# A change to a kernel

A Trainium2 kernel in Tile for eight cores. Each change is traced through the code before it is run; then its result is given, and at the end why.

## The inputs

From the reference program:

~~~python
D_MODEL = 1024
BATCH = 1
SEQ = 512
DEPTH = 2
GRID_W = 64
N_MIXERS = 2
NA_HEADS = 16
NA_HEAD_DIM = D_MODEL // NA_HEADS
NA_ROWS_MAX = 8
NA_KW = 16
NA_QB = 16
NA_KC = NA_QB + NA_KW
NEG_INF = -1e30
RW_HEAD = 64
RW_HEADS = D_MODEL // RW_HEAD
RW_DECAY_LORA = max(32, int(round(1.8 * D_MODEL ** 0.5 / 32)) * 32)
RW_ICLR_LORA = max(32, int(round(1.8 * D_MODEL ** 0.5 / 32)) * 32)
RW_GATE_LORA = max(32, int(round(0.6 * D_MODEL ** 0.8 / 32)) * 32)
RW_GN_EPS = 64e-5
D_FF = 2816
LN_EPS = 1e-5
DN_ALPHA = (2 * DEPTH) ** 0.25
DN_BETA = (8 * DEPTH) ** -0.25
kernel_name = "hybrid_natten_rwkv7_macaron_deepnorm"
_drawn_inputs = setup_float32
def setup_float32(seed: int = 0) -> dict:
    key = jax.random.key(0)
    ks = iter(jax.random.split(key, 32))
    D, F = D_MODEL, D_FF
    n_a = (DEPTH + 1) // 2
    n_b = DEPTH // 2
    nrm = lambda shape, s: jax.random.normal(next(ks), shape, jnp.float32) * s
    return {
        'x': nrm((BATCH, SEQ, D), 1.0),
        'ffn_w_in': nrm((DEPTH, 2, D, 2 * F), D ** -0.5),
        'ffn_w_out': nrm((DEPTH, 2, F, D), F ** -0.5 * DN_BETA),
        'ln_g': 1.0 + nrm((DEPTH, 3, D), 0.02),
        'ln_b': nrm((DEPTH, 3, D), 0.02),
        'na_w_qkv': nrm((n_a, D, 3 * D), D ** -0.5),
        'na_b_qkv': nrm((n_a, 3 * D), 0.02),
        'na_rpb': nrm((n_a, NA_HEADS, 2 * NA_ROWS_MAX - 1, 2 * NA_KW - 1), 0.02),
        'na_w_o': nrm((n_a, D, D), D ** -0.5 * DN_BETA),
        'na_b_o': nrm((n_a, D), 0.02),
        'rw_mix': jax.random.uniform(next(ks), (n_b, 6, D), jnp.float32),
        'rw_w_rkv': nrm((n_b, 3, D, D), D ** -0.5),
        'rw_w0': jax.random.uniform(next(ks), (n_b, 2, D), jnp.float32, -6.0, 0.0),
        'rw_w1': nrm((n_b, 2, D, RW_DECAY_LORA), D ** -0.5),
        'rw_w2': nrm((n_b, 2, RW_DECAY_LORA, D), 0.5 * RW_DECAY_LORA ** -0.5),
        'rw_a0': nrm((n_b, 2, D), 0.1),
        'rw_a1': nrm((n_b, 2, D, RW_ICLR_LORA), D ** -0.5),
        'rw_a2': nrm((n_b, 2, RW_ICLR_LORA, D), 0.5 * RW_ICLR_LORA ** -0.5),
        'rw_g1': nrm((n_b, D, RW_GATE_LORA), D ** -0.5),
        'rw_g2': nrm((n_b, RW_GATE_LORA, D), RW_GATE_LORA ** -0.5),
        'rw_k_k': 0.85 + nrm((n_b, D), 0.02),
        'rw_k_a': 1.0 + nrm((n_b, D), 0.02),
        'rw_r_k': nrm((n_b, RW_HEADS, RW_HEAD), 0.1),
        'rw_lnx_g': 1.0 + nrm((n_b, D), 0.02),
        'rw_lnx_b': nrm((n_b, D), 0.02),
        'rw_w_out': nrm((n_b, D, D), D ** -0.5 * DN_BETA),
    }
def setup_float32(seed=0):
    import zlib
    import numpy as np
    out = dict(_drawn_inputs(seed))
    spreads = {}
    factors = {'na_b_qkv': 6.971,
     'na_rpb': 33.338,
     'na_b_o': 3.519,
     'rw_w1': 8.0,
     'rw_w2': 8.0,
     'rw_a0': 7.185,
     'rw_k_k': 64.0,
     'rw_k_a': 8.0,
     'rw_lnx_g': 28.653,
     'rw_lnx_b': 27.211}
    for name, (base, spread) in spreads.items():
        noise = np.random.default_rng([zlib.crc32(name.encode()), seed]).standard_normal(out[name].shape)
        drawn = base * np.exp(spread * noise) if base else spread * noise
        out[name] = __import__('jax').numpy.asarray(drawn.astype(out[name].dtype))
    for name, factor in factors.items():
        out[name] = (out[name] * factor).astype(out[name].dtype)
    return out
def setup_inputs():
    return {k: jnp.asarray(v).astype(jnp.bfloat16) for k, v in setup_float32(0).items()}
~~~

## The kernel

This version passes the check below. Parts that the changes do not touch are left out, as marked.

~~~python
import math
from concourse import mybir
import concourse.bass as bass
BF = mybir.dt.bfloat16
F32 = mybir.dt.float32
ACT = mybir.ActivationFunctionType
ALU = mybir.AluOpType
AX = mybir.AxisListType
C8 = ("core_a", "core_b", "hbm")
G8 = [list(range(8))]
ALPHA = 4 ** 0.25
LN_EPS = 1e-5
GN_EPS = 64e-5
DECAY_C = math.exp(-0.5)
NEG = -1e30
def input_shard_spec():
    return {
        "ffn_w_out": (None, None, C8, None),
        "na_rpb": (None, C8, None, None),
        "rw_w_rkv": (None, None, None, C8),
        "rw_w0": (None, None, C8),
        "rw_w2": (None, None, None, C8),
# ... lines 23 to 31 left out
FT = [(0, 128), (128, 128), (256, 96)]
def kernel(tc, ins, outs):
    nc = tc.nc
    out = outs[0]
    pid = nc.partition_id()
    with (
        tc.sbuf_pool(name="wt", bufs=1) as wp,
# ... lines 39 to 42 left out
    ):
        def bank(dt=F32, n=512):
            return pp.tile([128, n], dt, tag="ps", name="ps")
        flip = [0]
        def evac(o, i, eng=None):
            if eng is None:
                eng = "av"[flip[0] % 2]
                flip[0] += 1
            if eng == "v":
                nc.vector.tensor_copy(o, i)
            else:
                nc.scalar.copy(o, i)
        def open_pool(name, bufs):
            g = tc.sbuf_pool(name=name, bufs=bufs, reuse_waits="tile")
            return g, g.__enter__()
        def close_pool(g):
            g.__exit__(None, None, None)
        SYNC = mybir.DependencyInfo(mybir.DependencyClass.Sync, mybir.DependencyReason.DATA)
        def after_(i, after, why="order"):
            if after is not None:
                tc.add_manual_dep(i.ins, after.ins.name, SYNC, reason=why)
            return i
        def dma(o, i, after=None):
            return after_(nc.sync.dma_start(out=o, in_=i), after, "load order")
        wz = cp.tile([128, 512], BF, name="wz")
        nc.vector.memset(wz[:], 0.0)
        def warm(n, src=None):
            ps = bank()
            src = wz[:] if src is None else src
            for _ in range(n):
                nc.tensor.matmul(ps[:, 0:src.shape[-1]], wz[:, 0:128], src, start=True, stop=True)
        warm(6)
        ident_f = cp.tile([128, 128], F32, name="ident_f")
        nc.gpsimd.memset(ident_f[:], 1.0)
        nc.gpsimd.affine_select(ident_f[:], ident_f[:], pattern=[[-1, 128]], compare_op=ALU.is_equal,
                                fill=0.0, base=0, channel_multiplier=1)
        ident = cp.tile([128, 128], BF, name="ident")
        nc.gpsimd.tensor_copy(ident[:], ident_f[:])
        w_in, w_out = {}, {}
        def load_win(l, s, after=None):
            src = ins["ffn_w_in"][l, s]
            w_in[l, s] = []
            for q in range(4):
                t = wp.tile([128, 2, 2, 352], BF, name=f"win{l}{s}{q}", tag=f"win{q}", bufs=2)
                for u in range(2):
                    dma(t[:, :, u, :], src[q * 256:(q + 1) * 256, bass.ds(pid * 352 + u * 2816, 352)].rearrange("(j p) n -> p j n", p=128), after)
                w_in[l, s].append(t)
        def load_wout(l, s, after=None):
            t = wp.tile([128, 3, 1024], BF, name=f"wout{l}{s}", tag="wout", bufs=2)
            dma(t[:, 0:2, :], ins["ffn_w_out"][l, s, 0:256, :].rearrange("(m p) n -> p m n", p=128), after)
            dma(t[0:96, 2, :], ins["ffn_w_out"][l, s, 256:352, :], after)
            w_out[l, s] = t
# ... lines 95 to 98 left out
        for t in range(2):
            xt = xip.tile([128, 1024], BF, name=f"xin{t}")
# ... lines 101 to 104 left out
        for t in range(2, 4):
            xt = xip.tile([128, 1024], BF, name=f"xin{t}")
            dma(xt[:], ins["x"][0, t * 128:(t + 1) * 128, :])
            xin.append(xt)
        lnr = xip.tile([96, 128], BF, name="lnr")
        dma(lnr[0:48], ins["ln_g"].rearrange("a b (j p) -> (a b j) p", p=128))
        dma(lnr[48:96], ins["ln_b"].rearrange("a b (j p) -> (a b j) p", p=128))
        mxr = xip.tile([59, 128], BF, name="mxr")
        dma(mxr[0:48], ins["rw_mix"][0].rearrange("m (j p) -> (m j) p", p=128))
        dma(mxr[48:56], ins["na_b_o"][0].rearrange("(j p) -> j p", p=128))
        for u in range(3):
            dma(mxr[56 + u:57 + u], ins["na_b_qkv"][0, bass.ds(pid * 128 + u * 1024, 128)].rearrange("(o p) -> o p", o=1))
        rpb_row = cp.tile([1, 1008], BF, name="rpbrow")
        nc.gpsimd.memset(rpb_row[:], 0.0)
        rpb_d = nc.dram_tensor("rpb_pad", [1008], BF)
        vcr = cp.tile([9, 128], BF, name="vcr")
        def load_vcr(after):
            dma(vcr[0:2], ins["rw_w0"][0], after)
            dma(vcr[2:4], ins["rw_a0"][0], after)
            for i, nm in enumerate(["rw_k_k", "rw_k_a"]):
                dma(vcr[4 + i:5 + i], ins[nm][:, :], after)
            dma(vcr[6:7], ins["rw_r_k"].rearrange("a h n -> a (h n)"), after)
            for i, nm in enumerate(["rw_lnx_g", "rw_lnx_b"]):
                dma(vcr[7 + i:8 + i], ins[nm][:, :], after)
        def new_xg(h):
            return op1.tile([128, 8, 8, 32], BF, name=f"xg{h}", tag=f"xg{h}", bufs=1)
        xg = [new_xg(0), new_xg(1)]
        xo = op1.tile([128, 8, 2, 32], F32, name="xo")
        def x_half(h):
            for t in (2 * h, 2 * h + 1):
                ps = bank(BF, 1024)
                pv = ps[:].rearrange("p (j t) -> p j t", j=8)
                for j in range(8):
                    nc.tensor.transpose(pv[:, j, :], xin[t][:, j * 128:(j + 1) * 128], ident[:])
                r0 = (t % 2) * 4
                for jj in range(2):
                    evac(xg[h][:, r0:r0 + 4, jj * 4:jj * 4 + 4, :].rearrange("p r j t -> p j r t"),
                         ps[:].rearrange("p (j r t) -> p j r t", j=8, r=4)[:, jj * 4:jj * 4 + 4])
            nc.gpsimd.tensor_copy(xo[:, :, h, :], xg[h][:, bass.ds(pid, 1), :, :].rearrange("p o j t -> p (o j) t"))
        i025 = cp.tile([128, 128], BF, name="i025")
        nc.gpsimd.tensor_scalar(i025[:], ident_f[:], 0.25, None, op0=ALU.mult)
        ones_d = cp.tile([128, 128], BF, name="ones_d")
        nc.gpsimd.memset(ones_d[:], 1.0 / 1024)
        lnf = cp.tile([128, 2, 2, 3, 8], F32, name="lnf")
        mxf = cp.tile([128, 59], F32, name="mxf")
        vf = cp.tile([128, 9], F32, name="vf")
        def setup_rows():
            ps = bank(BF, 1024)
            nc.tensor.transpose(ps[:, 0:96], lnr[:], ident[0:96, 0:96])
            nc.tensor.transpose(ps[:, 128:187], mxr[:], ident[0:59, 0:59])
            nc.vector.tensor_copy(lnf[:].rearrange("p a b c j -> p (a b c j)"), ps[:, 0:96])
            nc.vector.tensor_copy(mxf[:], ps[:, 128:187])
        def setup_rows2():
            ps = bank(BF, 1024)
            nc.tensor.transpose(ps[:, 0:9], vcr[:], ident[0:9, 0:9])
            nc.vector.tensor_copy(vf[:], ps[:, 0:9])
        def rsqrt(v, shape, pool, nm):
            I32 = mybir.dt.int32
            y = pool.tile(shape, F32, name=nm + "y", tag=nm + "y")
            t = pool.tile(shape, F32, name=nm + "t", tag=nm + "t")
            nc.vector.tensor_scalar(y[:].bitcast(I32), v[:].bitcast(I32), -0.5, float(0x5F3759DF), op0=ALU.mult, op1=ALU.add)
            for _ in range(2):
                nc.vector.tensor_tensor(t[:], y[:], y[:], ALU.mult)
                nc.vector.scalar_tensor_tensor(t[:], t[:], -0.5, v[:], op0=ALU.mult, op1=ALU.mult)
                nc.vector.scalar_tensor_tensor(y[:], t[:], 1.5, y[:], op0=ALU.add, op1=ALU.mult)
            return y
        def ln_a(zps, h):
            z = ap.tile([128, 8, 32], F32, name="lnz", tag="lnz")
            nc.vector.scalar_tensor_tensor(z[:], xo[:, :, h, :], ALPHA, zps, op0=ALU.mult, op1=ALU.add)
            zz = ap.tile([128, 8, 2, 32], BF, name="lnzz", tag="lnzz")
            nc.scalar.activation(zz[:, :, 1, :], z[:], ACT.Square)
            nc.vector.tensor_copy(zz[:, :, 0, :], z[:])
            return z, zz
        def ln_b(l, s, state, h, xbf):
            with tc.high_priority(offset=150):
                return ln_b_(l, s, state, h, xbf)
        def ln_b_(l, s, state, h, xbf):
            T = 32
# ... lines 183 to 187 left out
            mu = ap.tile([128, T], F32, name="lnmu", tag="lnmu")
            m2 = ap.tile([128, T], F32, name="lnm2", tag="lnm2")
            v = ap.tile([128, T], F32, name="lnv", tag="lnv")
# ... lines 191 to 199 left out
            t = ap.tile([128, 8, T], F32, name="lnt", tag="lnt")
            nc.vector.tensor_tensor(t[:], z[:], rstd[:].rearrange("p (o t) -> p o t", o=1).to_broadcast([128, 8, T]), ALU.mult)
            nc.vector.tensor_tensor(xbf, t[:], bb, ALU.add)
            def update():
                b2 = lnb2[:] if (l, s) == (0, 0) else lnf[:, 1, l, s, :]
                nc.gpsimd.tensor_tensor(xr, t[:], b2.rearrange("p (j o) -> p j o", o=1).to_broadcast([128, 8, T]), ALU.add)
            return update
        def all_gather(dst, src):
            with tc.collective(replica_groups=G8, shared_outs=[dst], sems=1) as cc:
                inc = cc.remote_dma_broadcast_einops(dst, src, remote_sem=cc.sems[0], repeat="R p f -> S p R f")
                cc.wait_inc(cc.sems[0], inc, acquire=[dst])
        def all_to_all(dst, src):
            with tc.collective(replica_groups=G8, shared_outs=[dst], sems=1) as cc:
                inc = cc.remote_dma_broadcast_einops(dst, src, remote_sem=cc.sems[0], rearrange="R p S f -> S p R f")
                cc.wait_inc(cc.sems[0], inc, acquire=[dst])
        def gather_x(h, xbf):
            x = new_xg(h)
            all_gather(x[:].rearrange("p r j t -> p r (j t)"), xbf)
            return x
        fills = []
        def fill(n, after):
            for _ in range(min(n, len(fills))):
                after_(fills.pop(0)(), after)
        marks = {}
        class Ffn:
            def __init__(self, l, s, final=None):
                self.l, self.s, self.final = l, s, final
                self.hT, self.recv, self.st, self.xs = {}, {}, {}, [None, None]
            def mm(self, ps, m, u, j, h, x):
                f0, fn = FT[m]
                i = nc.tensor.matmul(ps[0:fn, u * 256:(u + 1) * 256].rearrange("p (r t) -> p r t", r=8),
                                     w_in[self.l, self.s][j // 2][:, j % 2, u, f0:f0 + fn], x[:, :, j, :], start=(j == 0), stop=(j == 7))
                marks.setdefault(("in", self.l, self.s, h), i)
                self.last = i
            def act(self, m, pg, pu, h):
                fn = FT[m][1]
                if m == 0:
                    self.hT[h] = fp.tile([128, 3, 256], BF, name="hT", tag="hT")
                th = fp.tile([128, 256], F32, name="th", tag="th")
                nc.scalar.activation(th[0:fn], pg[0:fn, 0:256], ACT.Tanh, scale=0.5)
                nc.vector.scalar_tensor_tensor(th[0:fn], th[0:fn], 1.0, pg[0:fn, 0:256], op0=ALU.add, op1=ALU.mult)
                nc.vector.tensor_tensor(self.hT[h][0:fn, m, :], th[0:fn], pu[0:fn, 256:512], ALU.mult)
                if (self.l, self.s) in ((0, 1), (1, 0)):
                    fill(4, self.last)
            def s1(self, h, x, ms=(0, 1, 2)):
                for m in ms:
                    ps = bank()
                    for u in range(2):
                        for j in range(8):
                            self.mm(ps, m, u, j, h, x)
                    self.act(m, ps, ps, h)
            def s1_first(self, x):
                pss = [[bank(), bank()] for m in range(3)]
                for q in range(4):
                    for m in range(3):
                        for u in range(2):
                            for j in (2 * q, 2 * q + 1):
                                self.mm(pss[m][u], m, u, j, 0, x)
                for m in range(3):
                    self.act(m, pss[m][0], pss[m][1], 0)
            def s2(self, h):
                wo, hT = w_out[self.l, self.s], self.hT[h]
                part = fp.tile([128, 8, 8, 32], BF, name="part", tag="part")
                for jp in range(4):
                    ps = bank()
                    for jj in range(2):
                        j = jp * 2 + jj
                        for m, (f0, fn) in enumerate(FT):
                            nc.tensor.matmul(ps[:, jj * 256:(jj + 1) * 256], wo[0:fn, m, j * 128:(j + 1) * 128],
                                             hT[0:fn, m, :], start=(m == 0), stop=(m == 2))
                    evac(part[:, :, jp * 2:jp * 2 + 2, :].rearrange("p s j t -> p j s t"),
                         ps[:].rearrange("p (j s t) -> p j s t", j=2, s=8))
                self.recv[h] = fp.tile([128, 8, 256], BF, name="recv", tag="recv")
                all_to_all(self.recv[h][:], part[:].rearrange("p s j t -> p s (j t)"))
                if h == 1:
                    warm(22, part[:, 7].rearrange("p j t -> p (j t)"))
            def s3a(self, h):
                zp = bank()
                for r in range(8):
                    i = nc.tensor.matmul(zp[:, 0:256], i025[:], self.recv[h][:, r, :], start=(r == 0), stop=(r == 7))
                    marks.setdefault(("sum", self.l, self.s, h), i)
                self.st[h] = ln_a(zp[:, 0:256].rearrange("p (j t) -> p j t", j=8), h)
            def s3b(self, h):
                l, s = self.l, self.s
                xbf = fp.tile([128, 8, 32], BF, name="xbf", tag="xbf") if (l, s) != (1, 0) else own[:, h]
                upd = ln_b(l, 0 if s == 0 else 2, self.st[h], h, xbf[:])
                if self.final is None:
                    self.xs[h] = gather_x(h, xbf[:].rearrange("p j t -> p (j t)"))
                    upd()
                    return
                ps = bank(BF, 1024)
                for j in range(8):
                    nc.tensor.transpose(ps[0:32, j * 128:(j + 1) * 128], xbf[:, j, :], ident[:])
                ot = self.final.tile([32, 1024], BF, name="ot", tag="ot", bufs=2)
                nc.scalar.copy(ot[:, 0:512], ps[0:32, 0:512])
                nc.vector.tensor_copy(ot[:, 512:1024], ps[0:32, 512:1024])
                og = self.final.tile([32, 8, 1024], BF, name="og", tag="og", bufs=2)
                all_gather(og[:], ot[:])
                nc.sync.dma_start(out=out[0, h * 256:(h + 1) * 256, :].rearrange("(r t) d -> t r d", r=8), in_=og[:])
        def own_a(wmat, orv, h, mark=None):
            zp = bank()
            for j in range(8):
                for r in range(8):
                    i = nc.tensor.matmul(zp[:, j * 32:(j + 1) * 32], wmat[:, r, j * 128:(j + 1) * 128], orv[:, r, :],
                                         start=(r == 0), stop=(r == 7))
                    marks.setdefault(mark, i)
            return ln_a(zp[:, 0:256].rearrange("p (j t) -> p j t", j=8), h)
        def own_b(l, st, h):
            xbf = fp.tile([128, 8, 32], BF, name="xbf", tag="xbf")
            upd = ln_b(l, 1, st, h, xbf[:])
            x = gather_x(h, xbf[:].rearrange("p j t -> p (j t)"))
            upd()
            return x
# ... lines 313 to 316 left out
        bqf = cp.tile([128, 3], F32, name="bqf")
        lnb2 = cp.tile([128, 8], F32, name="lnb2")
        msk = at1.tile([128, 4, 32], F32, name="msk")
        flip_id = at1.tile([128, 128], BF, name="flip_id")
        bt = at1.tile([128, 2, 4, 8, 32], BF, name="bt")
        def att_loads():
            dma(rpb_row[:, 32:32 + 930], ins["na_rpb"].rearrange("a h r c -> a (h r c)"))
            dma(rpb_d[:].rearrange("(o n) -> o n", o=1), rpb_row[:])
            for hf in range(2):
                t = at1.tile([128, 296], BF, name=f"rpbx{hf}")
                for h in range(2):
                    base = 32 + h * 465 + (4 - hf * 4) * 31 - 16
                    src = bass.AP(tensor=rpb_d, offset=base, ap=[[31, 4], [1, 16], [1, 272]])
                    dma(t[h * 64:h * 64 + 64, 0:272], src)
                rpb_x.append(t)
        def att_masks():
            ci = at1.tile([128, 1], mybir.dt.int32, name="ci")
            cif = at1.tile([128, 1], F32, name="cif")
            nc.gpsimd.iota(ci[:], pattern=[[0, 1]], base=0, channel_multiplier=1)
            nc.vector.tensor_scalar(ci[:], ci[:], 15, None, op0=ALU.bitwise_and)
            nc.vector.tensor_copy(cif[:], ci[:])
            nc.vector.tensor_scalar(cif[:], cif[:], -1.0, 15.0, op0=ALU.mult, op1=ALU.add)
            flips = []
            for e in range(2):
                f = at1.tile([128, 128], F32, name=f"flipf{e}")
                nc.gpsimd.memset(f[:], 1.0)
                nc.gpsimd.affine_select(f[:], f[:], pattern=[[1, 128]], compare_op=ALU.is_equal, fill=0.0, base=-63 - 128 * e, channel_multiplier=1)
                flips.append(f)
            nc.gpsimd.tensor_tensor(flip_id[:], flips[0][:], flips[1][:], ALU.add)
            ki = at1.tile([128, 32], mybir.dt.int32, name="ki")
            kf = at1.tile([128, 32], F32, name="kf")
            nc.gpsimd.iota(ki[:], pattern=[[1, 32]], base=0, channel_multiplier=0)
            nc.vector.tensor_copy(kf[:], ki[:])
            for n in range(4):
                qs = at1.tile([128, 1], F32, name=f"qs{n}")
                nc.vector.tensor_scalar(qs[:], cif[:], float(16 * n - 8), 0.0, op0=ALU.add, op1=ALU.max)
                nc.vector.tensor_scalar(qs[:], qs[:], 48.0, float(-KC0[n]), op0=ALU.min, op1=ALU.add)
                d = at1.tile([128, 32], F32, name=f"kd{n}")
                nc.vector.tensor_scalar(d[:], kf[:], qs[:], None, op0=ALU.subtract)
                m1 = at1.tile([128, 32], F32, name=f"km{n}")
                nc.vector.tensor_scalar(m1[:], d[:], 0.0, NEG, op0=ALU.is_lt, op1=ALU.mult)
                nc.vector.tensor_scalar(d[:], d[:], 15.5, NEG, op0=ALU.is_gt, op1=ALU.mult)
                nc.vector.tensor_tensor(msk[:, n, :], m1[:], d[:], ALU.add)
        def att_bias():
            nc.gpsimd.tensor_copy(bqf[:], mxf[:, 56:59])
            nc.gpsimd.tensor_scalar(bqf[:, 0:1], bqf[:, 0:1], 0.125, None, op0=ALU.mult)
            for n in range(4):
                off = KC0[n] - 16 * n + 16
                for hf in range(2):
                    src = bass.AP(tensor=rpb_x[hf][:].tensor, offset=rpb_x[hf][:, off:off + 1].offset, ap=[list(rpb_x[hf][:].ap[0]), [31, 8], [1, 32]])
                    after_(nc.vector.tensor_tensor(bt[:, hf, n], src, msk[:, n:n + 1, :].to_broadcast([128, 8, 32]), ALU.add), marks["sum", 0, 0, 1])
        qbd = at1.tile([128, 8, 2, 64], BF, name="qbd")
        kT = at1.tile([128, 512], BF, name="kT")
        vT = at1.tile([128, 4, 2, 4, 32], BF, name="vT")
        def att_qkv(h, x):
            if True:
                for u in (1, 2, 0):
                    ps = bank()
                    for j in range(8):
                        i = nc.tensor.matmul(ps[:, 0:256].rearrange("p (r t) -> p r t", r=8), w_qkv[:, j, u, :], x[:, :, j, :],
                                             start=(j == 0), stop=(j == 7))
                        marks.setdefault(("qkv", h), i)
                    if u == 0:
                        for e in range(2):
                            pe = slice(e * 64, e * 64 + 64)
                            nc.scalar.activation(qbd[pe, h * 4:h * 4 + 4, e, :].rearrange("p n (r c) -> p n r c", r=4),
                                                 ps[pe, 0:256].rearrange("p (r n c) -> p n r c", r=4, n=4), ACT.Identity,
                                                 bias=bqf[pe, 0:1], scale=0.125)
                    elif u == 1:
                        nc.vector.tensor_scalar(kT[:, h * 256:(h + 1) * 256], ps[:, 0:256], bqf[:, 1:2], None, op0=ALU.add)
                    else:
                        for n in range(4):
                            src = ps[:, 0:256].rearrange("p (r c) -> p r c", r=4)[:, :, KC0[n]:KC0[n] + 32]
                            if n % 2 == 0:
                                nc.vector.tensor_scalar(vT[:, n, h], src, bqf[:, 2:3], None, op0=ALU.add)
                            else:
                                nc.scalar.activation(vT[:, n, h], src, ACT.Identity, bias=bqf[:, 2:3], scale=1.0)
        def att_core(op1, ap):
            k4 = kT[:].rearrange("p (r c) -> p r c", c=64)
            sps, Ps, rss = [], [], []
            for t in range(4):
                hf, np_ = t // 2, t % 2
                sp = bank()
                for nn in range(2):
                    n = np_ * 2 + nn
                    sv = sp[:, nn * 256:(nn + 1) * 256]
                    nc.tensor.matmul(sv, flip_id[:], bt[:, hf, n].rearrange("p r c -> p (r c)"), start=True, stop=False)
                    nc.tensor.matmul(sv.rearrange("p (r c) -> p r c", c=32), qbd[:, hf * 4 + n].rearrange("p e q -> p (e q)"),
                                     k4[:, :, KC0[n]:KC0[n] + 32], start=False, stop=True)
                sps.append(sp)
                nm = op1.tile([128, 2], F32, name=f"nm{t}")
                nc.vector.tensor_reduce(nm[:], sp[:].rearrange("p (n k) -> p n k", n=2), axis=AX.X, op=ALU.max, negate=True)
                rs = op1.tile([128, 2], F32, name=f"rs{t}")
                P = op1.tile([128, 2, 256], BF, name=f"P{t}")
# ... lines 411 to 415 left out
            vw = op1.tile([128, 8, 128], BF, name="vw")
# ... lines 417 to 422 left out
            orv = op1.tile([128, 2, 8, 32], BF, name="orv")
            opss = []
            for t in range(4):
# ... lines 426 to 436 left out
                pT = op1.tile([128, 4, 128], BF, name=f"pT{t}")
# ... lines 438 to 440 left out
                    for kt in range(2):
                        for e in range(2):
                            nc.tensor.matmul(opss[hf][e * 64:e * 64 + 64, n * 64:(n + 1) * 64], vw[:, n * 2 + kt, e * 64:e * 64 + 64],
                                             pT[:, nn * 2 + kt, e * 64:e * 64 + 64], start=(kt == 0), stop=(kt == 1))
                if np_ == 1:
                    ob = ap.tile([128, 256], BF, name="ob", tag="ob")
                    evac(ob[:].rearrange("p (r n c) -> p n r c", r=4, n=4), opss[hf][:, 0:256].rearrange("p (n r c) -> p n r c", n=4, r=4), "v")
                    all_to_all(orv[:, hf], ob[:].rearrange("p (s t) -> p s t", s=8))
            return orv
        HS = (slice(0, 64), slice(64, 128))
        def to_channels(tok, pool, nm, n):
            w = pool.tile([128, n, 2, 64], BF, name=nm + "w", tag=nm + "w")
            nc.vector.tensor_copy(w[:], tok.rearrange("p (i h o) -> p i h o", h=2, o=1).to_broadcast([128, n, 2, 64]))
            ps = bank()
            for i in range(n):
                nc.tensor.matmul(ps[:, i * 128:(i + 1) * 128], w[:, i].rearrange("p h c -> p (h c)"), ident[:], start=True, stop=True)
            return ps
        def mm_heads(o, lhsT, rhs, first=True):
            for e in HS:
                nc.tensor.matmul(o(e), lhsT(e), rhs(e), start=first, stop=True, skip_group_check=not first)
        def zero_bank():
            ps = bank()
            nc.tensor.matmul(ps[:], ident[:], zeros[:], start=True, stop=True, skip_group_check=True)
            return ps
        def c8(t):
            return t[:].rearrange("p (c t) -> p c t", t=64)
        def rwkv(f10, xbf_own, op1):
            pg1, pre = open_pool("rwpre", 1)
            xg = f10.xs
            xx = [fp.tile([128, 8, 8, 32], BF, name=f"xx{h}", tag="recv") for h in range(2)]
            ss = [fp.tile([128, 8, 8, 32], BF, name=f"ss{h}", tag="part") for h in range(2)]
            for h in range(2):
                x, s = xg[h], ss[h]
                nc.vector.tensor_tensor(s[:, 0:6, :, 1:31], x[:, 0:6, :, 0:30], x[:, 0:6, :, 2:32], ALU.add)
                nc.gpsimd.tensor_tensor(s[:, 6:8, :, 1:31], x[:, 6:8, :, 0:30], x[:, 6:8, :, 2:32], ALU.add)
                nc.vector.tensor_tensor(s[:, 1:8, :, 0], x[:, 0:7, :, 31], x[:, 1:8, :, 1], ALU.add)
                nc.vector.tensor_tensor(s[:, 0:7, :, 31], x[:, 0:7, :, 30], x[:, 1:8, :, 0], ALU.add)
                if h == 0:
                    nc.vector.tensor_copy(s[:, 0, :, 0], x[:, 0, :, 1])
                    nc.vector.scalar_tensor_tensor(xx[0][:, 0:7], s[:, 0:7], 0.5, x[:, 0:7], op0=ALU.mult, op1=ALU.subtract)
                else:
                    nc.vector.tensor_tensor(ss[0][:, 7, :, 31], xg[0][:, 7, :, 30], x[:, 0, :, 0], ALU.add)
                    nc.vector.tensor_tensor(s[:, 0, :, 0], xg[0][:, 7, :, 31], x[:, 0, :, 1], ALU.add)
                    nc.vector.tensor_copy(s[:, 7, :, 31], x[:, 7, :, 30])
                    nc.vector.scalar_tensor_tensor(xx[0][:, 7], ss[0][:, 7], 0.5, xg[0][:, 7], op0=ALU.mult, op1=ALU.subtract)
                    nc.vector.scalar_tensor_tensor(xx[1][:], s[:], 0.5, x[:], op0=ALU.mult, op1=ALU.subtract)
            xxo = pre.tile([128, 2, 8, 32], BF, name="xxo")
            for h in range(2):
                nc.gpsimd.tensor_copy(xxo[:, h], xx[h][:, bass.ds(pid, 1)].rearrange("p o j t -> p (o j) t"))
            acc = {}
            def x_part(u, src, w, h):
                for j in range(8):
                    nc.tensor.matmul(acc[u][:, h * 256:(h + 1) * 256].rearrange("p (r t) -> p r t", r=8), w[:, u, j, :], src[h][:, :, j, :],
                                     start=False, stop=True, skip_group_check=True)
            for u in (1, 0, 2):
                acc[u] = zero_bank()
            for h in range(2):
                for u in (1, 0, 2):
                    x_part(u, xg, w_rkv, h)
            hp = bank()
            for m in range(4):
                mn = 128 if m < 3 else 32
                o = hp[0:mn, m * 64:(m + 1) * 64].rearrange("p (h t) -> p h t", h=2)
                for j in range(8):
                    nc.tensor.matmul(o, lw[:, j, m * 128:m * 128 + mn], xbf_own[:, :, j, :], start=(j == 0), stop=False)
                for j in range(8):
                    nc.tensor.matmul(o, lw2[:, j, m * 128:m * 128 + mn], xxo[:, :, j, :], start=False, stop=(j == 7))
            hid = pre.tile([128, 4, 64], BF, name="hid")
            nc.gpsimd.memset(hid[:, 3, :], 0.0)
            nc.scalar.activation(hid[:, 0, :], hp[:, 0:64], ACT.Tanh)
            nc.vector.tensor_copy(hid[:, 1, :], hp[:, 64:128])
            sgt = pre.tile([128, 2, 64], F32, name="sgt")
            nc.scalar.activation(sgt[:, 0, :], hp[:, 128:192], ACT.Tanh, scale=0.5)
            nc.scalar.activation(sgt[0:32, 1, :], hp[0:32, 192:256], ACT.Tanh, scale=0.5)
            nc.vector.tensor_scalar(hid[:, 2, :], sgt[:, 0, :], 0.5, 0.5, op0=ALU.mult, op1=ALU.add)
            nc.vector.tensor_scalar(hid[0:32, 3, :], sgt[0:32, 1, :], 0.5, 0.5, op0=ALU.mult, op1=ALU.add)
            ha = pre.tile([128, 8, 4, 2, 32], BF, name="ha")
            all_gather(ha[:].rearrange("p r m h t -> p r (m h t)"), hid[:].rearrange("p m t -> p (m t)"))
            hv = ha[:].rearrange("p r m h t -> p m h r t")
            kb = pre.tile([128, 512], BF, name="kb")
            ksq = pre.tile([128, 512], BF, name="ksq")
            for h in range(2):
                x_part(1, xx, rkv2, h)
            nc.scalar.activation(ksq[:], acc[1][:], ACT.Square, scale=vf[:, 4:5])
            nc.scalar.copy(kb[:], acc[1][:])
            nps = bank()
            for i in range(4):
                nc.tensor.matmul(nps[:, i * 2:i * 2 + 2], ksq[:, i * 128:(i + 1) * 128], hsel[:], start=True, stop=True)
            sn = pre.tile([128, 8], F32, name="sn")
            nc.vector.tensor_scalar(sn[:], nps[:, 0:8], 1e-24, None, op0=ALU.max)
            rn8 = rsqrt(sn, [128, 8], pre, "kkn")
            for u in (0, 2):
                for h in range(2):
                    x_part(u, xx, rkv2, h)
            rn = to_channels(rn8[:], pre, "rn", 4)
            kkn = pre.tile([128, 512], BF, name="kkn")
            kkh = pre.tile([128, 512], BF, name="kkh")
            kks = pre.tile([128, 512], F32, name="kks", tag="kks")
# ... lines 539 to 541 left out
            rb = pre.tile([128, 512], BF, name="rb")
            nc.scalar.copy(rb[:], acc[0][:])
            vb = pre.tile([128, 512], BF, name="vb")
            nc.scalar.copy(vb[:], acc[2][:])
            def tr64(src):
                tp = bank(BF, 1024)
                for c in range(8):
                    for e in HS:
                        nc.tensor.transpose(tp[e, c * 64:(c + 1) * 64], src[e, c, :], ident[e, e])
                return tp[:, 0:512].rearrange("p (c d) -> p c d", c=8)
            vt = op1.tile([128, 8, 64], BF, name="vt")
            evac(vt[:], tr64(c8(vb)), "v")
            ar = [op1.tile([128, 8, 2, 64], BF, name=f"ar{z}") for z in range(2)]
            bk = [op1.tile([128, 2, 8, 64], BF, name=f"bk{z}") for z in range(2)]
            sc = [op1.tile([128, 2, 8, 2, 64], BF, name=f"sc{z}") for z in range(2)]
            yx = [op1.tile([128, 8, 2, 64], BF, name=f"yx{z}") for z in range(2)]
            bt_ = [op1.tile([128, 8, 64], BF, name=f"btok{z}") for z in range(2)]
            kt_ = [op1.tile([128, 8, 64], BF, name=f"ktok{z}") for z in range(2)]
            Lx = [[op1.tile([128, 8, 64], BF, name=f"L{z}{q}") for q in range(2)] for z in range(2)]
            Ltx = [[op1.tile([128, 8, 64], BF, name=f"Lt{z}{q}") for q in range(2)] for z in range(2)]
            Xx = [[op1.tile([128, 8, 64], BF, name=f"X{z}{q}") for q in range(2)] for z in range(2)]
            Dt = op1.tile([128, 2, 8], F32, name="Dt")
            kz = [pre.tile([128, 512], BF, name=f"kz{z}") for z in range(2)]
            Ep = [pre.tile([128, 8, 66], BF, name=f"Ep{z}") for z in range(2)]
            En = [pre.tile([128, 8, 66], BF, name=f"En{z}") for z in range(2)]
# ... lines 567 to 569 left out
            lam = [pre.tile([128, 512], F32, name=f"lam{z}", tag=f"lam{z}") for z in range(2)]
            cum = [pre.tile([128, 512], F32, name=f"cum{z}") for z in range(2)]
            ta = [pre.tile([128, 512], BF, name=f"ta{z}") for z in range(2)]
# ... lines 573 to 585 left out
            gb = pre.tile([128, 512], BF, name="gb")
            ga = op1.tile([128, 512], BF, name="ga")
            for z in range(2):
# ... lines 589 to 591 left out
                fz = pre.tile([128, 512], BF, name=f"fz{z}")
                nc.vector.tensor_scalar(fz[:], ta[z][:], ka[:, 0:1], ka[:, 1:2], op0=ALU.mult, op1=ALU.add)
                nc.vector.tensor_tensor(kz[z][:], fz[:], kb[:], ALU.mult)
                ba = pre.tile([128, 512], BF, name=f"ba{z}")
# ... lines 596 to 623 left out
            rks = pre.tile([128, 512], BF, name="rks")
            nc.gpsimd.tensor_tensor(rks[:], kz[0][:], kz[1][:], ALU.add)
            nc.gpsimd.tensor_tensor(rks[:], rks[:], rb[:], ALU.mult)
            for lev in range(5):
# ... lines 628 to 645 left out
                if lev == 0:
                    bps = bank()
                    marks["inv"] = nc.tensor.matmul(bps[:], bdrk[:], rks[:], start=True, stop=True)
                    bon = pre.tile([128, 512], F32, name="bon", tag="lam0")
                    gbb = op1.tile([128, 512], F32, name="gbb")
                    nc.scalar.copy(gb[:], gps[:])
                    nc.gpsimd.tensor_scalar(ga[:], gb[:], vf[:, 7:8], None, op0=ALU.mult)
                    bsb = pre.tile([128, 512], F32, name="bsb", tag="kks")
# ... lines 654 to 662 left out
            gh = [inv.tile([128, 8, 2, 64], BF, name=f"gh{z}") for z in range(2)]
            qT = [inv.tile([128, 512], BF, name=f"qT{z}") for z in range(2)]
            ph = [inv.tile([128, 8, 64], BF, name=f"phi{z}") for z in range(2)]
# ... lines 666 to 694 left out
            Z = {}
            for k in range(8):
                for z in range(2):
                    c = k if z == 0 else 7 - k
                    cs = slice(c * 64, (c + 1) * 64)
                    if k < 7:
# ... lines 701 to 703 left out
                        zn = ap.tile([128, 64], BF, name=f"Z{z}", tag=f"Z{z}")
# ... lines 705 to 709 left out
            orv = op1.tile([128, 2, 8, 32], BF, name="orv2")
            for h in range(2):
                sl = slice(h * 256, (h + 1) * 256)
                yb = ap.tile([128, 256], BF, name="yb", tag="yb")
# ... lines 714 to 716 left out
                mus = ap.tile([128, 256], F32, name="mus", tag="mus")
                nc.scalar.copy(mus[:], mp[:, 0:256])
                yc = ap.tile([128, 256], F32, name="yc", tag="yc")
                nc.vector.tensor_tensor(yc[:], yp[:, sl], mus[:], ALU.subtract)
                y2 = ap.tile([128, 256], BF, name="y2", tag="y2")
# ... lines 722 to 726 left out
                v = ap.tile([128, 4], F32, name="gv", tag="gv")
# ... lines 728 to 731 left out
                ob = ap.tile([128, 256], BF, name="ob2", tag="ob")
# ... lines 733 to 736 left out
            sts = [own_a(rw_wo, orv[:, h], h) for h in range(2)]
            xs = [own_b(1, sts[h], h) for h in range(2)]
            warm(14, sts[1][1][:].rearrange("p j a t -> p (j a t)"))
            return xs
        att_loads()
        w_qkv = at1.tile([128, 8, 3, 128], BF, name="wqkv")
        for u in range(3):
            dma(w_qkv[:, :, u, :], ins["na_w_qkv"][0, :, bass.ds(pid * 128 + u * 1024, 128)].rearrange("(j p) n -> p j n", p=128))
        nc.gpsimd.memset(qbd[:], 0.0)
        x_half(0)
        att_masks()
        rwp = wp
        w_rkv = rwp.tile([128, 3, 8, 128], BF, name="wrkv")
        lw = rwp.tile([128, 8, 416], BF, name="lw")
        rkv2 = rwp.tile([128, 3, 8, 128], BF, name="wrkv2")
        lw2 = rwp.tile([128, 8, 416], BF, name="lw2")
        w2z = rwp.tile([128, 2, 128], BF, name="w2z")
        a2z = rwp.tile([128, 2, 128], BF, name="a2z")
        g2 = rwp.tile([128, 2, 128], BF, name="g2")
        mixh = rwp.tile([128, 6, 8], BF, name="mixh")
        def load_rkv(after):
            for u in (1, 0, 2):
                dma(w_rkv[:, u], ins["rw_w_rkv"][0, u].rearrange("(j p) n -> p j n", p=128), after)
        def load_lora(after):
            for z in range(2):
                dma(lw[:, :, z * 64:z * 64 + 64], ins["rw_w1"][0, z].rearrange("(j p) n -> p j n", p=128), after)
                dma(lw[:, :, 128 + z * 64:128 + z * 64 + 64], ins["rw_a1"][0, z].rearrange("(j p) n -> p j n", p=128), after)
            dma(lw[:, :, 256:416], ins["rw_g1"][0].rearrange("(j p) n -> p j n", p=128), after)
            for z in range(2):
                dma(w2z[z * 64:z * 64 + 64, z, :], ins["rw_w2"][0, z], after)
                dma(a2z[z * 64:z * 64 + 64, z, :], ins["rw_a2"][0, z], after)
            dma(g2[:, 0, :], ins["rw_g2"][0, 0:128, :], after)
            dma(g2[0:32, 1, :], ins["rw_g2"][0, 128:160, :], after)
        def mix_w(w, w2, mi, n):
            def piece(j):
                def f():
                    m = mixh[:, mi, j:j + 2].rearrange("p (j o) -> p j o", o=1).to_broadcast([128, 2, n])
                    nc.vector.tensor_tensor(w2[:, j:j + 2], w[:, j:j + 2], m, ALU.mult)
                return f
            def piece_act(j):
                def f():
                    return nc.scalar.activation(w2[:, j], w[:, j], ACT.Identity, scale=mxf[:, mi * 8 + j:mi * 8 + j + 1])
                return f
            return [piece_act(j) for j in range(8)]
        for u, mi in ((1, 2), (0, 0), (2, 3)):
            fills += mix_w(w_rkv[:, u], rkv2[:, u], mi, 128)
        for c0, cn, mi in ((0, 128, 1), (128, 128, 4), (256, 160, 5)):
            fills += mix_w(lw[:, :, c0:c0 + cn], lw2[:, :, c0:c0 + cn], mi, cn)
        hself = rwp.tile([128, 2], F32, name="hself")
        hsel = rwp.tile([128, 2], BF, name="hsel")
        hsel64 = rwp.tile([128, 2], BF, name="hsel64")
        vh = rwp.tile([128, 4], F32, name="vh")
        ka = rwp.tile([128, 2], F32, name="ka")
        bdf = rwp.tile([128, 128], F32, name="bdf")
        bd1 = rwp.tile([128, 128], BF, name="bd1")
        bd64 = rwp.tile([128, 128], BF, name="bd64")
        bdrk = rwp.tile([128, 128], BF, name="bdrk")
        mk = rwp.tile([128, 2, 2, 64], BF, name="mk")
        mkl = rwp.tile([128, 2, 64], BF, name="mkl")
        idc = rwp.tile([128, 64], BF, name="idc")
        idr = rwp.tile([128, 8, 64], BF, name="idr")
        nkk = rwp.tile([128, 1], F32, name="nkk")
        cmask = rwp.tile([128, 8, 64], BF, name="cmask")
        zeros = rwp.tile([128, 512], BF, name="zeros")
        def rwkv_consts():
            nc.gpsimd.memset(w2z[:], 0.0)
            nc.gpsimd.memset(a2z[:], 0.0)
            nc.gpsimd.tensor_scalar(mixh[:].rearrange('p m j -> p (m j)'), mxf[:, 0:48], 1.0, None, op0=ALU.mult)
            nc.gpsimd.memset(hself[:], 0.0)
            nc.gpsimd.memset(hself[0:64, 0:1], 1.0)
            nc.gpsimd.memset(hself[64:128, 1:2], 1.0)
            nc.gpsimd.tensor_copy(hsel[:], hself[:])
            nc.gpsimd.tensor_scalar(hsel64[:], hself[:], 1.0 / 64, None, op0=ALU.mult)
            nc.gpsimd.tensor_scalar(vh[:], vf[:, 0:4], 0.5, None, op0=ALU.mult)
            nc.gpsimd.tensor_scalar(ka[:, 0:1], vf[:, 5:6], 0.5, None, op0=ALU.mult)
            nc.gpsimd.tensor_scalar(ka[:, 1:2], vf[:, 5:6], -0.5, 1.0, op0=ALU.mult, op1=ALU.add)
            nc.gpsimd.memset(bdf[:], 0.0)
            nc.gpsimd.memset(bdf[0:64, 0:64], 1.0)
            nc.gpsimd.memset(bdf[64:128, 64:128], 1.0)
            nc.gpsimd.tensor_copy(bd1[:], bdf[:])
            nc.gpsimd.tensor_scalar(bd64[:], bdf[:], 1.0 / 64, None, op0=ALU.mult)
            nc.gpsimd.tensor_scalar(bdrk[:], bdf[:], vf[:, 6:7], None, op0=ALU.mult)
            mf = rwp.tile([128, 128], BF, name="mf")
            for z in range(2):
                sg = 1 if z == 0 else -1
                for q in range(3):
                    if q < 2:
                        nc.gpsimd.affine_select(mf[:], bd1[:], pattern=[[sg, 128]], compare_op=ALU.is_ge, fill=0.0,
                                                base=-(1 - q), channel_multiplier=-sg)
                    else:
                        nc.gpsimd.affine_select(mf[:], bd1[:], pattern=[[-sg, 128]], compare_op=ALU.is_ge, fill=0.0,
                                                base=-1, channel_multiplier=sg)
                    for e in HS:
                        nc.gpsimd.tensor_copy(mk[e, z, q, :] if q < 2 else mkl[e, z, :], mf[e, e])
            for e in HS:
                nc.gpsimd.tensor_copy(idc[e, :], ident[e, e])
            nc.gpsimd.tensor_copy(idr[:], idc[:].rearrange("p (o t) -> p o t", o=1).to_broadcast([128, 8, 64]))
            nc.gpsimd.tensor_scalar(nkk[:], vf[:, 4:5], -1.0, None, op0=ALU.mult)
            nc.gpsimd.memset(cmask[:], 1.0)
            nc.gpsimd.memset(cmask[:, :, 0:1], 0.0)
            nc.gpsimd.memset(zeros[:], 0.0)
        def setup_b():
            nc.gpsimd.tensor_scalar(lnb2[:], mxf[:, 48:56], 1.0 / ALPHA, None, op0=ALU.mult)
            nc.gpsimd.tensor_tensor(lnb2[:], lnb2[:], lnf[:, 1, 0, 0, :], ALU.add)
        f = Ffn(0, 0)
        f.s1_first(xg[0])
        x_half(1)
        f.s2(0)
        f.s1(1, xg[1], (0, 1))
        setup_rows()
        setup_b()
        f.s3a(0)
        f.s1(1, xg[1], (2,))
        load_win(0, 1, marks["sum", 0, 0, 0])
        f.s3b(0)
        f.s2(1)
        f.s3a(1)
        f.s3b(1)
        att_bias()
        att_qkv(0, f.xs[0])
        warm(26, kT[:, 0:256])
        load_wout(0, 1, marks["qkv", 0])
        load_rkv(marks["sum", 0, 0, 1])
        att_qkv(1, f.xs[1])
        w_o = wp.tile([128, 8, 1024], BF, name="w_o", tag="wo", bufs=1)
        for q in range(2):
            dma(w_o[:, q * 4:q * 4 + 4], ins["na_w_o"][0, q * 512:(q + 1) * 512].rearrange("(r p) n -> p r n", p=128), marks["qkv", 1])
        load_vcr(marks["qkv", 1])
        orv = att_core(at1, at2)
        sts = [own_a(w_o, orv[:, h], h, ("own0", h)) for h in range(2)]
        load_win(1, 0, marks["own0", 0])
        xs = [own_b(0, sts[h], h) for h in range(2)]
        warm(14, sts[1][1][:].rearrange("p j a t -> p (j a t)"))
        close_pool(attg2)
        close_pool(attg1)
        close_pool(xin_pool)
        own = wp.tile([128, 2, 8, 32], BF, name="ownbf")
        f = Ffn(0, 1)
        f.s1(0, xs[0])
        load_wout(1, 0, marks["in", 0, 1, 0])
        setup_rows2()
        rwkv_consts()
        f.s2(0)
        f.s1(1, xs[1], (0, 1))
        f.s3a(0)
        f.s1(1, xs[1], (2,))
        load_lora(marks["sum", 0, 1, 0])
        f.s3b(0)
        f.s2(1)
        f.s3a(1)
        f.s3b(1)
        rw_wo = wp.tile([128, 8, 1024], BF, name="rw_wo", tag="wo", bufs=1)
        def rwo(q, after):
            dma(rw_wo[:, q * 4:q * 4 + 4], ins["rw_w_out"][0, q * 512:(q + 1) * 512].rearrange("(r p) n -> p r n", p=128), after)
        g = Ffn(1, 0)
        g.s1(0, f.xs[0])
        rwo(0, marks["in", 1, 0, 0])
        g.s2(0)
        g.s1(1, f.xs[1], (0, 1))
        g.s3a(0)
        g.s1(1, f.xs[1], (2,))
        rwo(1, marks["sum", 1, 0, 0])
        g.s3b(0)
        g.s2(1)
        g.s3a(1)
        g.s3b(1)
        g1_, q1 = open_pool("rw1", 1)
        xs = rwkv(g, own, q1)
        close_pool(g1_)
        fg, fin = open_pool("fin", 1)
        f = Ffn(1, 1, final=fin)
        f.s1(0, xs[0])
        f.s2(0)
        f.s1(1, xs[1], (0, 1))
        f.s3a(0)
        f.s1(1, xs[1], (2,))
        f.s3b(0)
        f.s2(1)
        f.s3a(1)
        f.s3b(1)
        close_pool(fg)
        close_pool(fpg)
~~~

## The check

Each version is built for the chip and then run in the instruction-level simulator with its race detector on. The run must end, and the outputs must be finite and agree with the reference within bounds. A version can fail by a data race, a semaphore race, a deadlock, NaN or inf, wrong values, a read of memory that it has not written, or a refusal by the build. The simulator fills memory that was never written with NaN and refuses most reads of bytes that still belong to an earlier tile. Tile gives a tile its slot at its first write; tiles of one tag take their slots in the order in which the code first writes them, while other ready work may be reordered; a deadlock over slots is found when the kernel is built.

## Change 1, to the kernel above

~~~diff
--- before.py
+++ after.py
@@ -271,8 +271,6 @@
                          ps[:].rearrange("p (j s t) -> p j s t", j=2, s=8))
                 self.recv[h] = fp.tile([128, 8, 256], BF, name="recv", tag="recv")
                 all_to_all(self.recv[h][:], part[:].rearrange("p s j t -> p s (j t)"))
-                if h == 1:
-                    warm(22, part[:, 7].rearrange("p j t -> p (j t)"))
             def s3a(self, h):
                 zp = bank()
                 for r in range(8):
@@ -368,9 +366,9 @@
         qbd = at1.tile([128, 8, 2, 64], BF, name="qbd")
         kT = at1.tile([128, 512], BF, name="kT")
         vT = at1.tile([128, 4, 2, 4, 32], BF, name="vT")
-        def att_qkv(h, x):
+        def att_qkv(h, x, us=(1, 2, 0)):
             if True:
-                for u in (1, 2, 0):
+                for u in us:
                     ps = bank()
                     for j in range(8):
                         i = nc.tensor.matmul(ps[:, 0:256].rearrange("p (r t) -> p r t", r=8), w_qkv[:, j, u, :], x[:, :, j, :],
@@ -469,7 +467,7 @@
             xg = f10.xs
             xx = [fp.tile([128, 8, 8, 32], BF, name=f"xx{h}", tag="recv") for h in range(2)]
             ss = [fp.tile([128, 8, 8, 32], BF, name=f"ss{h}", tag="part") for h in range(2)]
-            for h in range(2):
+            def shift(h):
                 x, s = xg[h], ss[h]
                 nc.vector.tensor_tensor(s[:, 0:6, :, 1:31], x[:, 0:6, :, 0:30], x[:, 0:6, :, 2:32], ALU.add)
                 nc.gpsimd.tensor_tensor(s[:, 6:8, :, 1:31], x[:, 6:8, :, 0:30], x[:, 6:8, :, 2:32], ALU.add)
@@ -484,9 +482,7 @@
                     nc.vector.tensor_copy(s[:, 7, :, 31], x[:, 7, :, 30])
                     nc.vector.scalar_tensor_tensor(xx[0][:, 7], ss[0][:, 7], 0.5, xg[0][:, 7], op0=ALU.mult, op1=ALU.subtract)
                     nc.vector.scalar_tensor_tensor(xx[1][:], s[:], 0.5, x[:], op0=ALU.mult, op1=ALU.subtract)
-            xxo = pre.tile([128, 2, 8, 32], BF, name="xxo")
-            for h in range(2):
-                nc.gpsimd.tensor_copy(xxo[:, h], xx[h][:, bass.ds(pid, 1)].rearrange("p o j t -> p (o j) t"))
+            shift(0)
             acc = {}
             def x_part(u, src, w, h):
                 for j in range(8):
@@ -494,9 +490,18 @@
                                      start=False, stop=True, skip_group_check=True)
             for u in (1, 0, 2):
                 acc[u] = zero_bank()
+            for u in (1, 0, 2):
+                x_part(u, xg, w_rkv, 0)
+                if u == 1:
+                    f10.s3a(1)
+                elif u == 0:
+                    f10.s3b(1)
+            shift(1)
+            xxo = pre.tile([128, 2, 8, 32], BF, name="xxo")
             for h in range(2):
-                for u in (1, 0, 2):
-                    x_part(u, xg, w_rkv, h)
+                nc.gpsimd.tensor_copy(xxo[:, h], xx[h][:, bass.ds(pid, 1)].rearrange("p o j t -> p (o j) t"))
+            for u in (1, 0, 2):
+                x_part(u, xg, w_rkv, 1)
             hp = bank()
             for m in range(4):
                 mn = 128 if m < 3 else 32
@@ -850,11 +855,13 @@
         load_win(0, 1, marks["sum", 0, 0, 0])
         f.s3b(0)
         f.s2(1)
+        att_qkv(0, f.xs[0], (1,))
         f.s3a(1)
+        att_qkv(0, f.xs[0], (2,))
         f.s3b(1)
         att_bias()
-        att_qkv(0, f.xs[0])
-        warm(26, kT[:, 0:256])
+        att_qkv(0, f.xs[0], (0,))
+        warm(22, kT[:, 0:256])
         load_wout(0, 1, marks["qkv", 0])
         load_rkv(marks["sum", 0, 0, 1])
         att_qkv(1, f.xs[1])
@@ -883,13 +890,15 @@
         load_lora(marks["sum", 0, 1, 0])
         f.s3b(0)
         f.s2(1)
-        f.s3a(1)
-        f.s3b(1)
         rw_wo = wp.tile([128, 8, 1024], BF, name="rw_wo", tag="wo", bufs=1)
         def rwo(q, after):
             dma(rw_wo[:, q * 4:q * 4 + 4], ins["rw_w_out"][0, q * 512:(q + 1) * 512].rearrange("(r p) n -> p r n", p=128), after)
         g = Ffn(1, 0)
-        g.s1(0, f.xs[0])
+        g.s1(0, f.xs[0], (0,))
+        f.s3a(1)
+        g.s1(0, f.xs[0], (1,))
+        f.s3b(1)
+        g.s1(0, f.xs[0], (2,))
         rwo(0, marks["in", 1, 0, 0])
         g.s2(0)
         g.s1(1, f.xs[1], (0, 1))
@@ -898,8 +907,6 @@
         rwo(1, marks["sum", 1, 0, 0])
         g.s3b(0)
         g.s2(1)
-        g.s3a(1)
-        g.s3b(1)
         g1_, q1 = open_pool("rw1", 1)
         xs = rwkv(g, own, q1)
         close_pool(g1_)
~~~

### Trace

1. The diff, hunk by hunk.
 - `Ffn.s2`: the `warm(22, part[:, 7]...)` for h == 1 is removed; it took one "ps" bank and read `part`.
 - `att_qkv` gains `us=(1, 2, 0)`; it touches `kT`, `vT`, `qbd`, `bqf`, "ps" banks and `marks["qkv", h]`.
 - `rwkv`: the shift loop becomes `shift(h)`, with only `shift(0)` run at once; it touches `xx` (tag "recv") and `ss` (tag "part").
 - `rwkv`: half-0 `x_part` calls are interleaved with `f10.s3a(1)` and `f10.s3b(1)`; then `shift(1)`, `xxo` and the half-1 `x_part` calls follow.
 - Main, layer 0: `att_qkv(0, f.xs[0], (1,))` moves ahead of `f.s3a(1)`, `(2,)` ahead of `f.s3b(1)`, and `(0,)` stays after `att_bias()`; the warm count goes from 26 to 22.
 - Main, `f = Ffn(0, 1)`: `s3a(1)` and `s3b(1)` move between the m pieces of `g.s1(0, ...)`.
 - Main, `g`: `s3a(1)` and `s3b(1)` leave the main body and go into `rwkv`.

2. The removed `warm`. Its matmuls write a throwaway bank and read `part`. No other line reads that bank, and it carried no semaphore. What goes with it is one reader of `part[1]`; the reader that matters, `all_to_all`, remains and still holds the tile until the send has read it.

3. `us` in `att_qkv`. With the default tuple, `att_qkv(1, f.xs[1])` runs u = 1, 2, 0 as written. The three calls for half 0 cover 1, 2, 0 once each, so `kT[:, 0:256]`, `vT[:, n, 0]` and `qbd[..., 0:4, ...]` are all produced. `marks.setdefault(("qkv", 0), i)` is set by the first call, before `load_wout(0, 1, marks["qkv", 0])` uses it. `x` is `f.xs[0]`, gathered by `f.s3b(0)`, which precedes all three calls.

4. Tags "recv" and "part" in `rwkv`. Question: can `shift(0)` want the slot that `f10.s3a(1)` has still to read? First writes under "recv" run g.recv[0], g.recv[1], xx0, xx1. The number of buffers is in a line left out, but the earlier version keeps xx0 and xx1 alive together (both are read by `x_part(1, xx, rkv2, h)`), and it writes `ss[1]` before the last read of `ss[0]`, so each tag has at least two. With two, xx0 takes the slot of g.recv[0], whose reader `s3a(0)` is already traced. xx1 is first written in `shift(1)`, after `s3a(1)` has read g.recv[1]. No cycle forms.

5. Is `xg[1]` bound when it is read? `xg = f10.xs` is the list object itself, and `self.xs[h] = gather_x(...)` stores into it in place. `shift(0)` and `x_part(u, xg, w_rkv, 0)` index only entry 0. `f10.s3b(1)` fills entry 1 on the second trip (u == 0), ahead of `shift(1)`. The `own[:, 1]` that `s3b(1)` writes is read by the `hp` matmuls, later in code.

6. The accumulators. `acc[1]`, `acc[0]`, `acc[2]` each hold a bank opened by a zeroing matmul, and `x_part` adds with `start=False`. The Trainium skill's PSUM page says a flagged first matmul clears the bits of its own 2 KiB bank only, so `zp` of `s3a(1)`, in another tile and hence another bank, cannot clear these. Three held banks plus `zp` and the statistics bank stay below the six that `s1_first` holds at once. `ln_b_` is partly left out, so its banks are not counted exactly.

7. `f.s3a(1)` and `f.s3b(1)` among the pieces of `g.s1(0)`. f.recv[1] is read before `g.s2(0)` writes a new "recv" tile. `xo[:, :, 1, :]` is updated by `f.s3b(1)` before `g.s3a(1)` reads it. `f.xs[1]` exists before `g.s1(1, f.xs[1], ...)`. `marks["in", 1, 0, 0]` is set by the first piece, before `rwo(0, ...)`. Nothing breaks in this hunk.

8. The moved `att_qkv(0, ..., (1,))`, read by read. On u = 1 it runs `nc.vector.tensor_scalar(kT[:, h * 256:(h + 1) * 256], ps[:, 0:256], bqf[:, 1:2], None, op0=ALU.add)`. Who writes `bqf`? It is declared by `bqf = cp.tile([128, 3], F32, name="bqf")`, which writes nothing. The printed writers are `nc.gpsimd.tensor_copy(bqf[:], mxf[:, 56:59])` and the 0.125 scaling of column 0. Both sit inside `att_bias()`, called once, after `f.s3b(1)`.

9. Could another line fill it earlier? `setup_rows()` fills `mxf`, and `setup_b()` fills `lnb2`; neither names `bqf`. `att_masks()` touches `ci`, `kf`, `flip_id` and `msk`. The lines left out just before the declaration cannot name a tile not yet made, and among the calls up to this point the only body partly left out is `ln_b_`, whose printed part does not name `bqf`. So the order of code is now: read `bqf[:, 1:2]`, `f.s3a(1)`, read `bqf[:, 2:3]` (four `vT` pieces, on Vector and Scalar), `f.s3b(1)`, write `bqf`.

10. Does dependency tracking repair this? Edges follow code order: a read traced before any write gets no producer to wait for, and the later copy gets only a write-after-read edge that keeps it behind those reads. The tile has not even been given a slot at that first read, since that comes with its first write. The 128 floats of column 1 are therefore unwritten when `kT` is formed, on every schedule. Of the three calls for half 0, only the `(0,)` call, placed after `att_bias()`, reads a valid `bqf`.

11. Weighing. The shift split, the list aliasing, the slot order and the PSUM groups all hold up. The certain fault is the bias tile, read for u = 1 and u = 2 before its only printed writer. It is met at the first of those reads, ahead of any NaN that could travel through `kT` and the softmax to an output. The forecast is a refused read of memory never written; a complaint by the builder about the same read is the less likely form.

Verdict before the run: it reads memory that it has not written, or goes out of bounds (chance of passing: 3 in 100).

### Result

The version read memory that it had not written, or went out of bounds.

~~~text
concourse.bass_interp.WorkerFailure: Worker process crashed during simulation: 1 (exit code 1), 2 (exit code 1), 3 (exit code 1), 4 (exit code 1), 5 (exit code 1), 6 (exit code 1), 7 (exit code 1)
Worker 1 raised RuntimeError: Attempt to read data for sbuf tensor bqf_187 (id: 30) accessed memory that's uninitialized
(The other workers' errors are in this exception's `raised`, and on stderr.)
~~~

## Trying a fix

Steps 8 to 10 already found this fault. The message's `bqf_187`, read by worker 1 while uninitialized, is the `bqf` whose columns the early `(1,)` and `(2,)` calls read. A repair must write it before both; `setup_b()` does, once `setup_rows()` has filled `mxf`.

~~~diff
--- before.py
+++ after.py
@@ -357,6 +357,4 @@
                 nc.vector.tensor_tensor(msk[:, n, :], m1[:], d[:], ALU.add)
         def att_bias():
-            nc.gpsimd.tensor_copy(bqf[:], mxf[:, 56:59])
-            nc.gpsimd.tensor_scalar(bqf[:, 0:1], bqf[:, 0:1], 0.125, None, op0=ALU.mult)
             for n in range(4):
                 off = KC0[n] - 16 * n + 16
@@ -844,4 +842,6 @@
             nc.gpsimd.tensor_scalar(lnb2[:], mxf[:, 48:56], 1.0 / ALPHA, None, op0=ALU.mult)
             nc.gpsimd.tensor_tensor(lnb2[:], lnb2[:], lnf[:, 1, 0, 0, :], ALU.add)
+            nc.gpsimd.tensor_copy(bqf[:], mxf[:, 56:59])
+            nc.gpsimd.tensor_scalar(bqf[:, 0:1], bqf[:, 0:1], 0.125, None, op0=ALU.mult)
         f = Ffn(0, 0)
         f.s1_first(xg[0])
~~~

Both writes of `bqf` now precede all three calls for half 0, so every bias column has a producer to wait for. No tile, bank or byte is added. What the first fault may have hidden is the rest of the change: `f10.s3a(1)` and `f10.s3b(1)` beside three held accumulators, with the pool counts and part of `ln_b_` left out. The slot order of "recv", "part" and "xg1" appears sound, so a pass is likely. Chance of passing: 88 in 100.

The patched version passed the check.

The run confirms the forecast: with both writes in `setup_b()`, the bias columns have a producer before every `att_qkv` call, and nothing else in the change fails in the simulator; the patched version was not run on a chip. This is a cure. It keeps the new order whole and gives up no part of the change. The two hunks are one move, tested together.

## Why change 1 failed

The rule that decides the case is that a read of a tile whose values are used needs an earlier write in code order, since a read traced ahead of any write has no producer to wait for. It comes from the message and the code. Before the change, `att_bias()` stood before the whole `att_qkv(0, f.xs[0])`, which protected these reads. A chip would be harmed too: the code gives `kT` and `vT` half 0 a bias from whatever bytes lie there.

The trace in hindsight. Steps 8 to 10 decided it and hold. Step 9 rested partly on left-out lines (`ln_b_` and those before the declaration); the result settles that none of them fills the bias tile in time. Steps 4 and 6 left the exact buffer count and the banks of `ln_b_` open. The patched version keeps the new order in `rwkv` and passed the check, which settles for this build that they suffice. No second fault showed.

To carry over. When a call is split and some pieces are moved earlier, list every operand each piece reads, small bias tiles included, and find the writing call for each; a helper left at the old place may hold the only write.
